# A change to a kernel

A Trainium2 kernel in Tile. Each change is traced through the code before it is run; then its result is given, and at the end why.

## The inputs

From the reference program:

~~~python
D_MODEL = 1024
BATCH = 1
SEQ = 256
DEPTH = 2
EPS = 1e-6
GLA_HEADS = 4
GLA_DK = 128
GLA_DV = 256
GLA_GATE_RANK = 16
GLA_GATE_TAU = 16.0
GLA_CHUNK = 64
GLA_PROJ = GLA_HEADS * (2 * GLA_DK + 2 * GLA_DV) + GLA_GATE_RANK
SWA_HEADS = 16
SWA_KV_HEADS = 4
SWA_GROUP = SWA_HEADS // SWA_KV_HEADS
SWA_HEAD_DIM = 64
SWA_WINDOW = 128
SWA_BLOCK = 128
ROT_DIM = SWA_HEAD_DIM // 4
ROPE_THETA = 500000.0
PEER_HEADS = 8
PEER_N_KEYS = 128
PEER_EXPERTS = PEER_N_KEYS * PEER_N_KEYS
PEER_TOPK = 16
PEER_QDIM = 256
PEER_BLOCK = 128
CHUNK = 64
Q_BLOCK = 128
D_FF = 4 * D_MODEL
A_HEADS = 4
A_DQK = 128
A_DV = D_MODEL // A_HEADS
B_HEADS = 8
B_NOPE = 128
B_ROPE = 64
B_VDIM = D_MODEL // B_HEADS
B_QLORA = 384
B_KVLORA = 256
ROPE_THETA_2 = 10000.0
N_A = DEPTH // 2
N_B = DEPTH - N_A
A_PROJ = A_HEADS * (2 * A_DQK + A_DV) + D_MODEL + 2 * A_HEADS
_drawn_inputs = setup_inputs
def setup_inputs(seed=0):
    out = dict(first_inputs(seed))
    for name, value in second_inputs(seed + 1).items():
        if name != "x":
            out[name + "_2"] = value
    return out
def setup_inputs(seed=0):
    import zlib
    import numpy as np
    out = dict(_drawn_inputs(seed))
    spreads = {}
    factors = {'norm_g': 3.314,
     'gla_b_g2': 4.359,
     'gla_norm_g': 7.062,
     'kv_mod_b': 6.407,
     'kv_norm_g': 8.0,
     'swa_sinks': 8.0,
     'mod_b_2': 2.682,
     'norm_g_2': 3.094,
     'a_head_norm_2': 8.0,
     'b_q_norm_2': 8.0,
     'kv_mod_b_2': 8.0,
     'kv_norm_2': 8.0,
     'kv_lora_norm_2': 8.0}
    for name, (base, spread) in spreads.items():
        noise = np.random.default_rng([zlib.crc32(name.encode()), seed]).standard_normal(out[name].shape)
        drawn = base * np.exp(spread * noise) if base else spread * noise
        out[name] = __import__('jax').numpy.asarray(drawn.astype(out[name].dtype))
    for name, factor in factors.items():
        out[name] = (out[name] * factor).astype(out[name].dtype)
    return out
~~~

## The kernel

This version passes the check below. Parts that the changes do not touch are left out, as marked.

~~~python
from collections import deque
from contextlib import ExitStack
import numpy as np
import concourse.bass as bass
import concourse.tile as tile
from concourse import act_sets, mybir
from concourse._compat import with_exitstack
F32 = mybir.dt.float32
F32R = mybir.dt.float32r
I32 = mybir.dt.int32
U32 = mybir.dt.uint32
AF = mybir.ActivationFunctionType
ALU = mybir.AluOpType
X = mybir.AxisListType.X
PSUM = bass.MemoryType.PSUM
TABLES = {n: i for i, n in enumerate(act_sets.set_names())}
T = 256
D = 1024
KD = D // 128
# ... lines 20 to 41 left out
):
    _cst(_n, _k)
def _constants():
    p = np.arange(128)
    f = np.arange(128)
    out = {}
    out["ident"] = np.eye(128)
    out["iota"] = np.tile(f, (128, 1))
    def rot(head, half):
        r = np.zeros((128, 128))
        for h in range(0, 128, head):
            for d in range(half):
                r[h + d, h + d + half] = -1.0
                r[h + d + half, h + d] = 1.0
        return r.T
    out["rot1"] = rot(64, 8)
    out["rot2"] = rot(64, 32)
    out["cmask"] = (p[:, None] <= f[None, :]) & (p[:, None] // 64 == f[None, :] // 64)
    swa = np.full((128, 384), NEG)
    swa[:, :128][p[:, None] >= f[None, :]] = 0.0
    m = np.arange(256)
    rel = p[:, None] + 128 - m[None, :]
    swa[:, 128:][(rel >= 0) & (rel < 128)] = 0.0
    out["swa"] = swa
    mla = np.full((128, 384), NEG)
    mla[:, :128][p[:, None] // 64 >= f[None, :] // 64] = 0.0
    mla[:, 128:][(128 + p[:, None]) // 64 >= m[None, :] // 64] = 0.0
    out["mla"] = mla
    sel = np.zeros((128, 4, 128))
    for h in range(4):
        sel[32 * h, h, :] = 1.0
    out["sel"] = sel.reshape(128, 512)
    return np.concatenate([out[n] for n in CONST if n != "_n"], 1).astype(np.float32)
def _inv_freqs():
    f = np.float32
    i1 = f(500000.0) ** (-np.arange(0, 16, 2, dtype=f) / f(16))
    i2 = f(10000.0) ** (-np.arange(0, 64, 2, dtype=f) / f(64))
    c1 = np.zeros(128, f)
    c2 = np.zeros(128, f)
    for h in range(0, 128, 64):
        c1[h:h + 8] = i1
        c1[h + 8:h + 16] = i1
        c2[h:h + 32] = i2
        c2[h + 32:h + 64] = i2
    return c1, c2
def _om(w):
    k, n = w.shape
    w = w.reshape(k // 128, 128, n // 128, 128)
    return [w[:, :, j].transpose(1, 0, 2).reshape(128, k) for j in range(n // 128)]
def _kom(w):
    k, n = w.shape
    b = w.reshape(k // 128, 128, n // 128, 128).transpose(1, 0, 2, 3).reshape(128, -1)
    return [b[:, i:i + 1024] for i in range(0, b.shape[1], 1024)]
def _km(w):
    return [w[k:k + 128] for k in range(0, w.shape[0], 128)]
def _pad(w, n):
    return np.concatenate([w, np.zeros((w.shape[0], n - w.shape[1]), w.dtype)], 1)
def _weight_chunks(a):
    c = []
    def zipped(*lists):
        return [x for group in zip(*lists) for x in group]
    w = a["gla_w_in"][0]
    c += zipped(_km(w[:, 2048:3072]), _km(w[:, 1024:2048]))
    c += _om(_pad(w[:, 3072:3088], 128))
    c += zipped(_om(w[:, 512:1024]), _om(w[:, :512]))
    c += _km(a["gla_w_out"][0])
    def peer(l):
        q = a["peer_w_q"][l]
        r = _kom(q[:, :384]) + _kom(q[:, 384:896]) + _om(q[:, 896:])
        u = a["peer_u"][l].reshape(128, 128, 8, 128)
        v = a["peer_v"][l].reshape(128, 128, 1024)
        r += [u[:, j].transpose(2, 1, 0).reshape(128, 1024) for j in range(128)]
        r += [v[:, j] for j in range(128)]
        return r
    c += peer(0)
    kv = a["kv_w"]
    c += _kom(kv)
    heads = []
    for j in range(8):
        lo = 8 * (j // 4) + j % 4
# ... lines 122 to 128 stand in the diff
        w1 = a["ffn_w1_2"][l]
        r = _kom(w1[:, :128 * GROUP])
        w1 = _om(w1)
        w2 = _km(a["ffn_w2_2"][l])
        r += w1[GROUP:LEAD]
        for j in range(32):
            r += w1[j + LEAD:j + LEAD + 1] + [w2[j]]
        return r
    w = a["a_w_in_2"][0]
    kq = [x for h in range(0, 512, 128) for x in (w[:, 512 + h:640 + h], w[:, h:h + 128])]
    c += _kom(np.concatenate([np.repeat(w[:, 3072:3080], 32, axis=1)] + kq[:2], 1))
    c += _km(w[:, 1024:2048])
    c += [x for m in kq[2:] for x in _om(m)]
    og = w[:, 2048:3072].reshape(4, 2, 128, 2, 512).transpose(3, 0, 2, 1, 4)
    c += [og[e, i].reshape(128, 1024) for e in range(2) for i in range(4)]
    c += _km(a["a_w_out_2"][0])
    c += ffn(0)
    wd = a["w_dkv_2"]
    c += _kom(np.concatenate([wd, wd[:, 256:320]], 1))
    c += _kom(a["b_w_qa_2"][0])
    wu = a["w_ukv_2"].reshape(256, 8, 256)
    kn = _om(wu[:, :, :128].reshape(256, 1024))
    c += [np.concatenate(kn[4 * i:4 * i + 4], 1) for i in range(2)]
    c += _km(wu[:, :, 128:].reshape(256, 1024))
    wb = a["b_w_qb_2"][0].reshape(384, 8, 192)
    for j in range(4):
        rope = np.concatenate([wb[:, 2 * j, 128:], wb[:, 2 * j + 1, 128:]], 1)
        c.append(np.concatenate(_om(rope) + _om(wb[:, 2 * j, :128]), 1))
        c += _om(wb[:, 2 * j + 1, :128])
    c += _km(a["b_w_o_2"][0])
    c += ffn(1)
    return c
def _widths():
    full = 1024
    w = [full] * (1 + 4 + 4 + 8 + 8 + 8)
    w += [full] * (16 + 128 + 128)
    w += [full] * (2 + 2 + 8 + 8)
    w += [full] * (16 + 128 + 128)
    w += [full] * (2 + 4 + 4 + 8 + 8 + 8 + 64)
    w += [full] * (3 + 3 + 2 + 2)
    w += [768, 384] * 4
    w += [full] * (8 + 64)
    return w
WIDTHS = _widths()
MOD_ORDER = []
def _mods(base, parts):
    for q in parts:
        MOD_ORDER.extend(range(base + 8 * q, base + 8 * q + 8))
for _k in range(8):
    MOD_ORDER.extend((8 + _k, _k))
_mods(0, (2, 4, 3, 5))
_mods(96, (1, 0))
_mods(48, (1, 0, 2, 4, 3, 5))
_mods(112, (1, 0, 2, 4, 3, 5))
_mods(208, (1, 0))
_mods(160, (1, 0, 2, 4, 3, 5))
def _mod_tiles(a):
    def rows(w):
        return w.T.reshape(-1, 128, D)
    every = [rows(a["mod_w"][0]), rows(a["mod_w"][1]), rows(a["kv_mod_w"]),
             rows(a["mod_w_2"][0]), rows(a["mod_w_2"][1]), rows(a["kv_mod_w_2"])]
    out = np.empty((224, 128, D), np.float32)
    starts = (0, 48, 96, 112, 160, 208)
    where = {n: i for i, n in enumerate(MOD_ORDER)}
    for s, r in zip(starts, every):
        for i in range(r.shape[0]):
            out[where[s + i]] = r[i]
    return out
def _columns(a):
    def col(v):
        return np.asarray(v).reshape(-1, 128).T
    i1, i2 = _inv_freqs()
    g = a["a_b_gates_2"][0]
    parts = {
        "modb": np.concatenate([col(a["mod_b"]), col(a["kv_mod_b"]), col(a["mod_b_2"]),
                                col(a["kv_mod_b_2"])], 1),
        "norm_g": col(a["norm_g"]), "kv_norm_g": col(a["kv_norm_g"]),
        "final_g": col(a["final_norm_g"]), "norm_g2": col(a["norm_g_2"]),
        "kv_norm2": col(a["kv_norm_2"]), "b_g2": col(a["gla_b_g2"]),
        "b_q_norm": col(a["b_q_norm_2"]), "kv_lora": col(a["kv_lora_norm_2"]),
# ... lines 209 to 214 left out
class Stream:
    RAW, HI, LO = 3, 3, 3
    def __init__(self, k, dram):
        self.k, self.nc, self.dram = k, k.nc, dram
        self.off = [0]
        for w in WIDTHS:
            self.off.append(self.off[-1] + 128 * w)
# ... lines 222 to 250 left out
    def next(self, budget=1400, prepare=True):
        i = self.at
        if prepare:
            self.prepare()
            self.k.pump(budget)
        self.at += 1
        return self.hi.pop(i), self.lo.pop(i)
class Region:
    def __init__(self, ap):
        self.ap, self.at, self.tags = ap, 0, {}
    def tile(self, shape, dtype, name=None, tag=None, bufs=1):
        n = int(np.prod(shape[1:]))
        key = tag or name
        if key not in self.tags:
            self.tags[key] = ([self.cut(n) for _ in range(bufs)], [0])
        tiles, at = self.tags[key]
        at[0] += 1
        t = tiles[at[0] % bufs]
        return t if dtype == F32 else t.bitcast(dtype)
# ... lines 270 to 273 left out
class Stats:
    def __init__(self, k, pool, dim, n, dst=None, tag=""):
        self.k, self.pool, self.dim, self.n, self.dst, self.tag = k, pool, dim, n, dst, tag
        self.seen, self.squares, self.ready, self.first = 0, deque(), deque(), True
        self.ss = k.pw([128, T])
    def add(self, src, scale=1.0):
        q = self.pool.tile([128, T], F32, name="sq", tag="sq" + self.tag, bufs=6)
        self.k.nc.scalar.activation(q, src, AF.Square, scale=scale)
        self.squares.append((self.seen, q))
        self.seen += 1
    def pairs(self, lag=0):
        while self.squares and self.squares[0][0] + lag < self.seen:
# ... lines 286 to 294 left out
            self.ready.append((i, q))
# ... lines 296 to 314 left out
class Fold:
    def __init__(self, k, pool, a, b, squares=None, name="xa", second=None, prep=()):
        self.k, self.a, self.second, self.prep = k, a, second, prep
# ... lines 318 to 321 left out
        if second is not None:
            self.stats.append(Stats(k, squares, D, KD, tag="2"))
# ... lines 324 to 329 left out
    def tile(self, d):
        nc, k = self.k.nc, self.k
        hi, lo = (t[:, d, :T] for t in self.x)
        a = self.a[:, d:d + 1]
        nc.scalar.activation(hi, k.x[:, d], AF.Copy, scale=a)
        for i, st in enumerate(self.stats):
            st.add(k.x[:, d], self.second[:, d:d + 1] if i else 1.0)
        self.end()
        self.late = lambda: nc.vector.scalar_tensor_tensor(lo, k.x[:, d], a, hi.bitcast(F32), op0=ALU.mult,
                                                           op1=ALU.subtract)
        if d % 2:
            for st in self.stats:
                st.pairs(2)
        k.prepare(self.prep, d)
# ... lines 344 to 358 left out
class Kernel:
    def __init__(self, ctx, tc, ins, out, dump=None, stop=None):
# ... lines 361 to 364 left out
        self.live = []
        self.later = ExitStack()
        self.dump_to, self.stop = dump or {}, stop
    def pump(self, budget):
        self.credit = min(self.credit + budget, 2 * budget)
        while self.credit > 0 and self.bg:
            cost = next(self.bg[0], None)
# ... lines 372 to 377 left out
        if self.mod_gen is not None:
            self.mod_due += self.mod_rate
            while self.mod_due >= 1 and self.mod_gen is not None:
                self.mod_due -= 1
                if next(self.mod_gen, None) is None:
# ... lines 383 to 385 left out
    def finish_mods(self):
        for _ in self.mod_gen or ():
            pass
        self.mod_gen = None
    def finish(self, gen):
        while gen in self.bg:
            for _ in self.bg[0]:
# ... lines 393 to 405 left out
    def pw(self, shape):
        return self.psum.tile(shape, F32, name="w", tag="w", bufs=4)
    def pacc(self):
        return [self.psum.tile([128, 512], F32, name="acc", tag="acc", bufs=4) for _ in range(4)]
# ... lines 410 to 418 left out
    def linear(self, out, x, chunk, n=KD, at=0):
        wh, wl = chunk
        for k in range(n):
            s = slice((at + k) * 128, (at + k + 1) * 128)
            self.mm3(out, (wh[:, s], wl[:, s]), (x[0][:, k], x[1][:, k]), k == 0, k == n - 1)
    def linears(self, outs, x, each=lambda: None):
        n = len(outs)
        for c in range(n):
            wh, wl = self.w.next()
            for k in range(8 * c // n, (8 * c + 7) // n + 1):
                js = [j for j in range(n) if 8 * c <= k * n + j < 8 * c + 8]
                for ws, xs in ((wh, x[0]), (wl, x[0]), (wh, x[1])):
                    for j in js:
                        i = k * n + j - 8 * c
                        self.nc.tensor.matmul(outs[j], ws[:, i * 128:(i + 1) * 128], xs[:, k],
                                              start=k == 0 and ws is wh and xs is x[0],
                                              stop=k == KD - 1 and xs is x[1], skip_group_check=True)
            each()
    def first_linears(self, outs, f):
        r = []
        left = [len(outs)]
        def each():
            left[0] -= 1
            if left[0] == 1:
                self.w.prepare()
                r.append(f.close())
        self.linears(outs, f.x, each)
        return r[0]
    def accumulate(self, acc, chunk, x, first, last, each=lambda d: None):
# ... lines 448 to 454 left out
    def tokens(self, acc, x, chunk, k, first, last):
        wh, wl = chunk
        for b in range(2):
            t = slice(b * 128, (b + 1) * 128)
            for (xs, ws, f, l) in ((0, 0, first, False), (0, 1, False, False), (1, 0, False, last)):
                for h in range(2):
                    s = slice(h * 512, (h + 1) * 512)
                    self.nc.tensor.matmul(acc[2 * b + h], x[xs][:, k, t], (wh, wl)[ws][:, s],
                                          start=f, stop=l, skip_group_check=True)
    def mods(self, lo, hi, pool, bufs, ahead=2, each=False, c=None):
# ... lines 465 to 477 left out
        for i in range(lo, hi):
# ... lines 479 to 481 left out
            self.nc.vector.scalar_tensor_tensor(t, t, 1.0, self.cact, op0=ALU.mult, op1=ALU.mult,
                                                accum_out=self.modc[:, n:n + 1])
            if each:
                self.nc.vector.tensor_add(self.modc[:, n:n + 1], self.modc[:, n:n + 1], self.col("modb", n))
            elif n % 8 == 7:
                self.nc.vector.tensor_add(self.modc[:, n - 7:n + 1], self.modc[:, n - 7:n + 1],
# ... lines 488 to 508 left out
    def gain(self, pool, sc, g, name):
        a = pool.tile([128, 8], F32, name=name, tag=name)
        self.nc.vector.scalar_tensor_tensor(a, self.modc[:, sc:sc + 8], 1.0, g, op0=ALU.add,
                                            op1=ALU.mult)
        return a
    def pair(self, pool, n, name, bufs=1):
# ... lines 515 to 523 left out
    def normed(self, pool, srcs, r, a, b, name, after=lambda d: None, prep=((0, 3, 3),)):
        nc = self.nc
        h = self.pair(pool, len(srcs), name) if isinstance(name, str) else name
        late = None
        for d, s in enumerate(srcs):
            late = self.normed_tile(pool, s, r, a[:, d:d + 1], None if b is None else b[:, d:d + 1], h, d, late)
            after(d)
            self.prepare(prep, d)
        late()
        return h
# ... lines 534 to 539 left out
    def columns(self, pool, r, name):
        p = self.pw([128, 2, 128])
# ... lines 542 to 563 left out
    def xs(self):
        return [self.x[:, d] for d in range(KD)]
    def split(self, pool, src, shape, name, bufs=2):
# ... lines 567 to 571 left out
    def evacuate(self, acc, dst):
        for i, (a, d) in enumerate(zip(acc, dst)):
            (self.nc.vector.tensor_copy if i % 2 else self.nc.scalar.copy)(d, a)
    def add_gated(self, acc, x, g, a, b, second=None, prep=()):
        self.folds = ExitStack()
        F = self.folds.enter_context(self.tc.tile_pool(name=f"fold{g}", bufs=1, side="right", reuse_waits="tile"))
        f = Fold(self, F, a, b, F, second=second, prep=prep)
        chunk = self.w.next(prepare=False)
        self.w.prepare(-1)
        f.shift()
        def each(d):
            self.nc.vector.scalar_tensor_tensor(self.x[:, d], self.part(acc, d), self.modc[:, g + d:g + d + 1],
# ... lines 584 to 588 left out
    def add_sandwich(self, pool, acc, x, g, gn):
        nc = self.nc
        gg = self.late.tile([128, 8], F32, name="gg", tag="gg")
        nc.vector.tensor_mul(gg, self.modc[:, g:g + 8], gn)
        y = self.late.tile([128, KD, T], F32, name="y", tag="y")
        chunk = self.w.next(prepare=False)
# ... lines 595 to 611 left out
    def refresh(self, s, between=lambda: None):
        y, r, _ = self.sandwich
# ... lines 614 to 617 left out
    def fold(self, pool, a, b, prep=()):
        f = Fold(self, pool, a, b, pool, prep=prep)
# ... lines 620 to 673 left out
    def rotate(self, pool, ps, rot, cos, sin, outs, xs=None):
        nc = self.nc
        if xs is None:
            xs = pool.tile([128, T], F32, name="rx", tag="rx", bufs=3)
            nc.scalar.copy(xs, ps)
        yield
        p = self.pw([128, T])
        nc.tensor.matmul(p, rot, xs, start=True, stop=True)
        t = pool.tile([128, T], F32, name="rt", tag="rt", bufs=2)
        nc.vector.tensor_mul(t, p, sin)
        nc.vector.tensor_mul(xs, xs, cos)
        for part, dst in outs:
            nc.vector.tensor_add(dst[part], xs[part], t[part])
        yield
    def run(self):
        nc, tc, ctx = self.nc, self.tc, self.ctx
        self.wpool = ctx.enter_context(tc.tile_pool(name="wpool", bufs=1))
        self.keep = ctx.enter_context(tc.tile_pool(name="keep", bufs=1))
        self.psum = ctx.enter_context(tc.tile_pool(name="psum", bufs=1, space=PSUM))
# ... lines 693 to 699 left out
        self.modc = self.keep.tile([128, 224], F32, name="modc")
# ... lines 701 to 720 left out
    def step(self):
        for g in list(self.live):
            try:
                next(g)
            except StopIteration:
                self.live.remove(g)
# ... lines 727 to 733 left out
    def head_out(self, o2, h, out, g):
        nc = self.nc
        p = self.pw([128, 2, T])
# ... lines 737 to 747 left out
    def states(self, kd, v, dec, S, width):
        nc = self.nc
        for n in range(3):
            p = self.pw([128, width])
# ... lines 752 to 765 left out
    def gla(self):
        with self.tc.tile_pool(name="gla", bufs=1, reuse_waits="tile") as P:
            self._gla(P)
    def _gla(self, P):
# ... lines 770 to 774 left out
        for _ in range(3):
            next(mods)
        w.load(2)
        self.r = self.rstd(P, self.xs(), D, self.act_c)
        h = self.pair(P, KD, "h")
        og, acc = [self.pw([128, 512]) for _ in range(4)], self.pacc()
        ga = P.tile([128, 8], F32, name="ga")
        for k in range(KD):
            next(mods)
            next(mods)
# ... lines 785 to 787 left out
            nc.vector.scalar_tensor_tensor(ga[:, k:k + 1], self.modc[:, 8 + k:9 + k], 1.0, self.col("norm_g", k),
                                           op0=ALU.add, op1=ALU.mult)
            w.high(2 * k + 1)
            low = self.normed_tile(P, self.x[:, k], self.r, ga[:, k:k + 1], self.modc[:, k:k + 1], h, k,
# ... lines 792 to 795 left out
            self.tokens(og, h, w.next(prepare=False), k, k == 0, k == KD - 1)
# ... lines 797 to 803 left out
            self.tokens(acc, h, w.next(prepare=False), k, k == 0, k == KD - 1)
# ... lines 805 to 840 left out
        def gates(i):
            s = slice(2 * i, 2 * i + 2)
            e1, e2, e3, bb = E1[:, s], E2[:, s], E3[:, s], b[:, s]
            z = self.pw([128, 2, T])
# ... lines 845 to 868 left out
        def head(hd):
# ... lines 870 to 874 left out
            pt = self.pw([128, 2, 128])
            for t in range(2):
                nc.tensor.transpose(pt[:, t], E3[:, hd, t * 128:(t + 1) * 128], self.ident)
            ps = self.pw([128, 2, 128])
# ... lines 879 to 892 left out
            po = self.pw([128, 2, 256])
# ... lines 894 to 906 left out
        acc = self.pacc()
        starts = {1: [gates(0)], 2: [gates(1)], 6: [head(0)], 7: [head(1)], 8: [head(2)], 9: [head(3)]}
        for n in range(19):
            if n == 7:
                self.mod_rate = 1.75
            if n < 9:
                p = self.pw([128, T])
                self.linear(p, h, w.next())
# ... lines 915 to 922 left out
            else:
                i = n - 12
                self.accumulate(acc, w.next(), (oT[0][:, i], oT[1][:, i]), i == 0, False)
            self.live += starts.get(n, [])
            self.step()
        self.finish_mods()
        self.add_gated(acc, (oT[0][:, 7], oT[1][:, 7]), 16, self.gain(P, 32, self.col("norm_g", 8, 8), "ua"),
                       self.modc[:, 24:32], prep=())
    def peer(self, l):
        nc, tc, w = self.nc, self.tc, self.w
        base = 48 * l
        with tc.tile_pool(name=f"peer{l}", bufs=1, reuse_waits="tile") as Q, ExitStack() as first:
            AG = [None, Q.tile([128, 128 - self.NA, T], F32, name="AG")]
            with tc.tile_pool(name=f"peeru{l}", bufs=1, reuse_waits="tile") as P:
                self._peer_u(P, AG, l, base, first)
            with tc.tile_pool(name=f"peerv{l}", bufs=1, reuse_waits="tile") as P:
# ... lines 939 to 941 left out
                for j in range(127):
# ... lines 943 to 947 left out
                    if j == self.NA + 14:
# ... lines 949 to 957 left out
                        if l == 0:
                            scratch = [AG[1][:, i] for i in range(3)]
                            scratch[0] = scratch[0].bitcast(I32)
                            self.bg.append(self.rope("inv1", *self.rotary, scratch))
                    self.accumulate(acc, w.next(), wp.pop(j), j == 0, False)
                self.finish_mods()
                self.tables("natural_log_exp_and_others")
                if l == 0:
                    a = self.gain(P, 104, self.col("kv_norm_g", 0, 8), "na")
                    self.add_gated(acc, wp.pop(127), base + 40, a, self.modc[:, 96:104], prep=((0, 4, 4),))
                else:
                    a = self.gain(P, 120, self.col("norm_g2", 0, 8), "na")
                    nc.vector.tensor_mul(a, a, self.col("final_g", 0, 8))
                    self.add_gated(acc, wp.pop(127), base + 40, a, self.modc[:, 112:120],
                                   root, prep=((0,3,4),))
# ... lines 973 to 975 left out
    def _peer_u(self, P, AG, l, base, front):
# ... lines 977 to 1014 left out
        def topk_head(hd):
# ... lines 1016 to 1029 left out
            for n, (s, b) in enumerate(each):
# ... lines 1031 to 1033 left out
            for n, (s, b) in enumerate(each):
# ... lines 1035 to 1037 left out
            for n, (s, b) in enumerate(each):
                nc.vector.tensor_reduce(IS[:, b, s, hd], eq[:, n], axis=X, op=ALU.add)
            yield 1350
        def topk_end():
# ... lines 1042 to 1055 left out
            for b in range(2):
                p = self.pw([128, 3, 128])
# ... lines 1058 to 1065 left out
        acc = self.pacc()
# ... lines 1067 to 1107 left out
        def query(i, p, r=None):
            q = Z.tile([128, T], F32, "q", bufs=4)
            if r is None:
                nc.scalar.copy(q, p)
            else:
                self.folded(R, p, r, q)
            yield
            ps = self.pw([128, 2, 128])
            for b in range(2):
                nc.tensor.matmul(ps[:, b], q[:, b * 128:(b + 1) * 128], sk[:, i % 2], start=True, stop=True)
            nc.scalar.copy(S[:, :, i // 2, i % 2], ps)
            if i % 2:
                self.bg.append(topk_head(i // 2))
                if i == 15:
                    self.bg.append(TK)
            yield
        TK, PL = topk_end(), place()
        outs = [self.pw([128, T + 2]) for _ in range(3)]
        r = self.first_linears(outs, self.f)
        self.folds.close()
        self.later.close()
        AG[0] = front.enter_context(tc.tile_pool(name=f"first{l}", bufs=1, side="right", reuse_waits="tile")
                                    ).tile([128, self.NA, T], F32, name="AGf")
        def first(d):
            if 0 <= d < 0 + 3:
                self.live.append(query(d - 0, outs[d - 0], r))
                next(self.live[-1])
        self.normed(R, self.xs(), r, a, self.modc[:, base + 24:base + 32], h, first, ((0,1,3),(1,4,6)))
        outs = [b[:, :T] for b in acc]
        self.linears(outs, h)
        for i, p in enumerate(outs):
            self.live.append(query(3 + i, p))
        self.step()
        for i in range(7, 16):
            p = self.pw([128, T])
            if i == 9:
                self.tables("gelu_and_others")
            self.linear(p, h, w.next(1800))
            self.live.append(query(i, p))
            self.step()
        def evac(j, p):
            n = done["tokens"]
            if n < T:
                nc.scalar.activation(self.ag(AG, j)[:, n:], p[:, n:], AF.Gelu)
            if n:
                ge = P.tile([128, T], F32, name="ge", tag="ge", bufs=2)
                nc.scalar.activation(ge[:, :n], p[:, :n], AF.Gelu)
                ag = self.ag(AG, j)
                nc.vector.tensor_mul(ag[:, :n], ag[:, :n], ge[:, :n])
            done["tiles"] = j + 1
        prev = None
        for j in range(128):
            if j == 90:
                self.finish(TK)
            if TK not in self.bg and not self.live and PL is not None:
                if next(PL, None) is None:
                    PL = None
            ch = w.next()
            p = self.pw([128, T])
            self.linear(p, h, ch)
            self.step()
            if prev is not None:
                evac(*prev)
            prev = (j, p)
        evac(*prev)
        for _ in PL or ():
            pass
    def swa(self):
        with self.tc.tile_pool(name="swa", bufs=1, reuse_waits="tile") as P:
            self._swa(P)
    def _swa(self, P):
        nc, w = self.nc, self.w
        rot = self.const("rot1", P)
        mask = self.const("swa", P)
        kz = P.tile([128, 4, T], F32, name="kz")
        nc.gpsimd.memset(kz, 0.0)
        vz = P.tile([128, 4, 2, 128], F32, name="vz")
        nc.gpsimd.memset(vz, 0.0)
        a2 = self.gain(P, 56, self.col("norm_g", 16, 8), "qa")
        f = self.f
# ... lines 1188 to 1194 stand in the diff
        vs = P.tile([128, 2, T], F32, name="vs")
        def keys(i):
            self.folded(P, outs[i], r, ks[:, i])
            yield
            yield from self.rotate(P, None, rot, cos, sin, [(slice(0, 64), kz[:, 2 * i]),
                                                            (slice(64, 128), kz[:, 2 * i + 1])], ks[:, i])
        def values(i):
            self.folded(P, outs[2 + i], r, vs[:, i])
            yield
            p = self.pw([128, 2, 128])
            for b in range(2):
                nc.tensor.transpose(p[:, b], vs[:, i, b * 128:(b + 1) * 128], self.ident)
            for g in range(2):
                c = slice(64 * g, 64 * g + 64)
                nc.scalar.copy(vz[:, 2 * i + g, :, c], p[:, :, c])
            yield
        self.live += [keys(0), keys(1), values(0), values(1)]
        oT = self.pair(P, 8, "oT")
        def attend(j, p):
            q = P.tile([128, T], F32, name="q", tag="q", bufs=4)
            yield from self.rotate(P, p, rot, cos, sin, [(slice(0, 128), q)])
            sm = P.tile([128, 2, 384], F32, name="sm", tag="sm", bufs=4)
            st = P.tile([128, 2, 12], F32, name="st", tag="st", bufs=4)
            kv = 2 * (j // 4)
            heads = (8 * (j // 4) + j % 4, 8 * (j // 4) + j % 4 + 4)
            for e in range(2):
                ps = self.pw([128, 384])
                nc.tensor.matmul(ps[:, 0:128], q[:, 0:128], kz[:, kv + e, 0:128], start=True, stop=True)
                nc.tensor.matmul(ps[:, 128:384], q[:, 128:256], kz[:, kv + e], start=True, stop=True)
                nc.vector.scalar_tensor_tensor(sm[:, e], ps, 0.125, mask, op0=ALU.mult, op1=ALU.add)
            yield from self.softmax(P, sm, st, [self.col("sinks", hd) for hd in heads])
            pT = yield from self.transposed(P, sm)
            po = self.pw([128, T])
            for e in range(2):
                nc.tensor.matmul(po[:, :128], vz[:, kv + e, 0], pT[e][:, 0], start=e == 0, stop=e == 1)
            for e in range(2):
                nc.tensor.matmul(po[:, 128:], vz[:, kv + e, 0], pT[e][:, 1], start=e == 0, stop=False)
# ... lines 1232 to 1251 stand in the diff
                       self.gain(P, 80, self.col("norm_g", 24, 8), "ua"), self.modc[:, 72:80], prep=())
    def softmax(self, P, sm, st, sinks):
        nc = self.nc
        rm = st[:, :, 0:3]
        parts = [(e, b, (slice(0, 128), slice(128, 384))[b]) for e in range(2) for b in range(2)]
        nc.vector.tensor_reduce(rm, sm.rearrange("p e (m k) -> p e m k", m=3), axis=X, op=ALU.max)
        nc.vector.tensor_tensor(rm[:, :, 1:2], rm[:, :, 1:2], rm[:, :, 2:3], op=ALU.max)
        if sinks is not None:
            for e in range(2):
                nc.vector.tensor_scalar(rm[:, e, 0:2], rm[:, e, 0:2], sinks[e], None, op0=ALU.max)
            for e in range(2):
                nc.vector.tensor_scalar(st[:, e, 8:10], rm[:, e, 0:2], sinks[e], -1.0, op0=ALU.subtract,
                                        op1=ALU.mult)
        nc.vector.tensor_scalar(st[:, :, 4:6], rm[:, :, 0:2], -1.0, None, op0=ALU.mult)
        yield
        for e, b, s in parts:
            nc.scalar.activation(sm[:, e, s], sm[:, e, s], AF.Exp, bias=st[:, e, 4 + b:5 + b],
                                 accum_out=st[:, e, 6 + b:7 + b])
        if sinks is not None:
            nc.scalar.activation(st[:, :, 8:10], st[:, :, 8:10], AF.Exp)
            nc.vector.tensor_add(st[:, :, 6:8], st[:, :, 6:8], st[:, :, 8:10])
        nc.vector.reciprocal(st[:, :, 10:12], st[:, :, 6:8])
        yield
        for e, b, s in parts:
            nc.scalar.activation(sm[:, e, s], sm[:, e, s], AF.Copy, scale=st[:, e, 10 + b:11 + b])
        yield
    def transposed(self, P, sm):
        nc, out = self.nc, []
        for e in range(2):
            pt = self.pw([128, 3, 128])
            for m in range(3):
                nc.tensor.transpose(pt[:, m], sm[:, e, m * 128:(m + 1) * 128], self.ident)
            t = P.tile([128, 3, 128], F32, name="pT", tag="pT", bufs=4)
            nc.scalar.copy(t, pt)
            out.append(t)
        yield
        return out
    def final_norm(self):
        for d in range(KD):
            self.nc.vector.scalar_tensor_tensor(self.x[:, d], self.x[:, d], self.col("final_g", d), self.r,
                                                op0=ALU.mult, op1=ALU.mult)
            yield 700
    def mlstm(self):
        with self.tc.tile_pool(name="mlstm", bufs=1, reuse_waits="tile") as P, ExitStack() as later:
            self._mlstm(P, later)
    def _mlstm(self, P, later):
        nc, w = self.nc, self.w
        H = 4
        cmask = self.const("cmask", P)
        sel = self.const("sel", P)
        reset = P.tile([128, 4, 64], F32, name="reset")
        nc.gpsimd.memset(reset, 1.0)
        nc.gpsimd.memset(reset[:, :, 0:1], 0.0)
        low = P.tile([128, 4, 64], F32, name="low")
        nc.gpsimd.memset(low, 0.0)
        nc.gpsimd.memset(low[:, :, 0:1], -3.0e38)
        kd = P.tile([128, H, 2, 2, 128], F32, name="kd")
        nc.gpsimd.memset(kd, 0.0)
        qz = P.tile([128, H, 2, 2, 128], F32, name="qz")
        nc.gpsimd.memset(qz, 0.0)
        v = P.tile([128, 2, H, 258], F32, name="v")
        nc.gpsimd.memset(v[:, :, :, 256:258], 1.0)
        mp = P.tile([128, 5], F32, name="mp")
        nc.gpsimd.memset(mp, 0.0)
        ip = P.tile([128, 4, 64], F32, name="ip")
        fp = P.tile([128, 4, 64], F32, name="fp")
        flat = lambda t: t.rearrange("p c s -> p (c s)")
        ks = P.tile([128, H, T], F32, name="ks")
        qs = P.tile([128, H, T], F32, name="qs")
        A = P.tile([128, 4, 64], F32, name="A")
        B = P.tile([128, 4, 64], F32, name="B")
        rows = P.tile([128, 2, 4, 64], F32, name="rows")
        M, W = rows[:, 0], rows[:, 1]
        three = P.tile([128, 2, 4, 64], F32, name="three")
        wk, fl = three[:, 0], three[:, 1]
        cc = P.tile([128, 3, 2, H], F32, name="cc")
        ss = P.tile([128, H, 2], F32, name="ss")
        rr = P.tile([128, H, 2], F32, name="rr")
        dn = P.tile([128, H, 2], F32, name="dn")
        dec = P.tile([128, H, 4], F32, name="dec")
        def gates():
# ... lines 1333 to 1354 left out
            for i, t in enumerate((A, wk, fl)):
                p = self.pw([128, 2, 128])
# ... lines 1357 to 1360 left out
        def head(hd):
            pb = self.pw([128, 512])
# ... lines 1363 to 1375 left out
            pt = self.pw([128, 2, 128])
            for t in range(2):
                nc.tensor.transpose(pt[:, t], ks[:, hd, t * 128:(t + 1) * 128], self.ident)
            ps = self.pw([128, 2, 128])
# ... lines 1380 to 1393 left out
            po = [self.pw([128, 258]) for _ in range(2)]
# ... lines 1395 to 1419 left out
        outs = [self.pw([128, T + 2]) for _ in range(2)]
        outs += [self.psum.tile([128, 512], F32, name="acc", tag="acc", bufs=4)[:, :T + 2] for _ in range(2)]
# ... lines 1422 to 1442 left out
        h = self.normed(P, self.xs(), r, a, self.modc[:, 112:120], "h", products)
# ... lines 1444 to 1446 left out
        acc = self.pacc()
        for k in range(KD):
            self.tokens(acc, h, w.next(), k, k == 0, k == KD - 1)
            if k == 0:
                self.start_mods(self.mods(186, 200, P, 3, 2, c="c2"), 0.7)
            if k == 1:
                self.live.append(gates())
            self.step()
# ... lines 1455 to 1457 left out
        for n in range(6):
            p = self.pw([128, T])
            self.linear(p, h, w.next())
# ... lines 1461 to 1465 left out
            if n in starts:
                self.live.append(starts.pop(n))
            self.step()
        for e in range(2):
            acc = [self.psum.tile([128, 512], F32, name="acc", tag="acc", bufs=4) for _ in range(2)]
            for c in range(4):
                wh, wl = w.next()
                for kk in range(2):
                    k, s = 2 * c + kk, slice(512 * kk, 512 * kk + 512)
                    for b in range(2):
                        t = slice(b * 128, (b + 1) * 128)
                        for m, (x, y) in enumerate(((0, wh), (0, wl), (1, wh))):
                            nc.tensor.matmul(acc[b], h[x][:, k, t], y[:, s], start=k == 0 and m == 0,
                                             stop=k == KD - 1 and m == 2, skip_group_check=True)
                self.step()
# ... lines 1481 to 1484 left out
            self.live += [gated(2 * e), gated(2 * e + 1)]
        acc = self.pacc()
        for i in range(7):
            self.accumulate(acc, w.next(), (oT[0][:, i], oT[1][:, i]), i == 0, False)
            self.step()
        assert not self.live
        self.finish_mods()
        self.add_sandwich(P, acc, (oT[0][:, 7], oT[1][:, 7]), 112 + 16, self.col("norm_g2", 8, 8))
    def ffn(self, l):
        nc, w = self.nc, self.w
        base = 112 + 48 * l
        with self.tc.tile_pool(name=f"ffn{l}", bufs=1, reuse_waits="tile") as P:
            a = self.gain(P, base + 32, self.col("norm_g2", 32 * l + 16, 8), "fa")
            f = self.fold(P, a, self.modc[:, base + 24:base + 32], ((1,4,6),))
            def square(p):
# ... lines 1500 to 1505 left out
                y.append((h, l))
# ... lines 1507 to 1509 left out
            outs = [self.pw([128, T + 2]) for _ in range(3)]
            outs.append(self.psum.tile([128, 512], F32, name="acc", tag="acc", bufs=4)[:, :T + 2])
            r = self.first_linears(outs, f)
            y = deque()
            def linear():
                p = self.pw([128, T + 2])
                self.linear(p, f.x, w.next())
                return p
            live = [square(p) for p in outs]
            for n in (0, 1, 0, 0):
                next(live[n])
            w.prepare()
            for n in (1, 1, 2, 3, 2, 3, 2, 3):
                next(live[n])
            def up():
                p = linear()
                w.high(w.at + w.HI)
                up = square(p)
                next(up)
                next(up)
                return up
            for j in range(31):
# ... lines 1532 to 1537 left out
                chunk = w.next()
                if j + LEAD < 32:
                    next(last)
# ... lines 1541 to 1543 left out
            if l == 1:
                self.sandwich[2](5, 6, 7)
                for i, d in enumerate((0, 2, 4, 6)):
# ... lines 1547 to 1549 left out
    def mla(self):
        with self.tc.tile_pool(name="mla", bufs=1, reuse_waits="tile") as P:
            self._mla(P)
    def _mla(self, P):
# ... lines 1554 to 1559 left out
        a2 = self.gain(P, 168, self.col("norm_g2", 32, 8), "qa")
        f = self.fold(P, a1, self.modc[:, 208:216], ())
# ... lines 1562 to 1564 left out
        f2 = Fold(self, P, a2, self.modc[:, 160:168], name="xb", prep=())
# ... lines 1566 to 1572 left out
        outs2 = [self.pw([128, T + 2]) for _ in range(2)] + banks[3:]
# ... lines 1574 to 1585 left out
        self.live.append(parts())
        self.linears(outs2, f2.x, self.step)
# ... lines 1588 to 1592 left out
        for i in range(2):
            ch = w.next()
            for j in range(2):
                p = self.psum.tile([128, 2, T], F32, name="acc", tag="acc", bufs=4)
                for e in range(2):
                    self.linear(p[:, e], cn, ch, 2, 4 * j + 2 * e)
                k = 4 * i + 2 * j
                nc.vector.tensor_tensor(kn[:, k:k + 2], p, rk[:, None, :].to_broadcast([128, 2, T]), op=ALU.mult)
            self.step()
        for j in range(3):
            self.folded(P, outs2[j], r, qa[:, j])
# ... lines 1604 to 1608 left out
        acc = self.pacc()
        for k in range(2):
            self.tokens(acc, cn, w.next(), k, k == 0, k == 1)
# ... lines 1612 to 1615 left out
        def attend(j, p, q2):
            qr = P.tile([128, T], F32, name="qr", tag="qr", bufs=3)
            yield from self.rotate(P, p, rot, cos, sin, [(slice(0, 128), qr)])
            sm = P.tile([128, 2, 384], F32, name="sm", tag="sm", bufs=4)
            st = P.tile([128, 2, 12], F32, name="st", tag="st", bufs=4)
            for e in range(2):
                hd = 2 * j + e
                ps = self.pw([128, 384])
                nc.tensor.matmul(ps[:, 0:128], q2[:, e, 0:128], kn[:, hd, 0:128], start=True, stop=False)
                nc.tensor.matmul(ps[:, 0:128], qr[:, 0:128], kr[:, e, 0:128], start=False, stop=True)
                nc.tensor.matmul(ps[:, 128:384], q2[:, e, 128:256], kn[:, hd], start=True, stop=False)
                nc.tensor.matmul(ps[:, 128:384], qr[:, 128:256], kr[:, e], start=False, stop=True)
                for b, s in enumerate((slice(0, 128), slice(128, 384))):
                    nc.vector.scalar_tensor_tensor(sm[:, e, s], ps[:, s], rqc[:, b:b + 1], mask[:, s],
                                                   op0=ALU.mult, op1=ALU.add)
            yield from self.softmax(P, sm, st, None)
            pT = yield from self.transposed(P, sm)
            for e in range(2):
                hd = 2 * j + e
                s = slice(hd * 128, (hd + 1) * 128)
                po = self.pw([128, T])
                nc.tensor.matmul(po[:, :128], v[:, 0, s], pT[e][:, 0], start=True, stop=True)
                nc.tensor.matmul(po[:, 128:], v[:, 0, s], pT[e][:, 1], start=True, stop=False)
                nc.tensor.matmul(po[:, 128:], v[:, 1, s], pT[e][:, 2], start=False, stop=True)
                nc.scalar.copy(oT[0][:, hd], po)
                nc.vector.tensor_sub(oT[1][:, hd], po, oT[0][:, hd].bitcast(F32))
            yield
        for j in range(4):
            q2 = P.tile([128, 2, T], F32, name="q2", tag="q2", bufs=3)
            ch = w.next()
            pr = self.pw([128, T])
            self.linear(pr, qn, ch, 3, 0)
            p = self.pw([128, T])
            self.linear(p, qn, ch, 3, 3)
            self.live.append(attend(j, pr, q2))
            self.step()
# ... lines 1652 to 1654 left out
            p = self.pw([128, T])
            self.linear(p, qn, w.next(), 3, 0)
# ... lines 1657 to 1660 left out
            self.step()
        acc = self.pacc()
        for j in range(7):
            self.accumulate(acc, w.next(), (oT[0][:, j], oT[1][:, j]), j == 0, False)
            self.step()
        assert not self.live
# ... lines 1667 to 1697 left out
~~~

## The check

Each version is built for the chip and then run in the instruction-level simulator with its race detector on. The run must end, and the outputs must be finite and agree with the reference within bounds. A version can fail by a data race, a semaphore race, a deadlock, NaN or inf, wrong values, a read of memory that it has not written, or a refusal by the build. The simulator fills memory that was never written with NaN and refuses most reads of bytes that still belong to an earlier tile. Tile gives a tile its slot at its first write; tiles of one tag take their slots in the order in which the code first writes them, while other ready work may be reordered; a deadlock over slots is found when the kernel is built.

## Change 1, to the kernel above

~~~diff
--- before.py
+++ after.py
@@ -122,7 +122,7 @@
         heads += [lo, lo + 4]
     wq = a["swa_w_q"][0].reshape(D, 16, 64)[:, heads].reshape(D, D)
     wo = a["swa_w_out"][0].reshape(16, 64, D)[heads].reshape(D, D)
-    c += _kom(wq[:, :256]) + _om(wq[:, 256:])
+    c += _kom(wq[:, :384]) + _om(wq[:, 384:])
     c += _km(wo)
     c += peer(1)
     def ffn(l):
@@ -1188,7 +1188,7 @@
         outs = [self.pw([128, T + 2]) for _ in range(3)]
         outs.append(self.psum.tile([128, 512], F32, name="acc", tag="acc", bufs=4)[:, :T + 2])
         r = self.first_linears(outs, f)
-        h = self.normed(P, self.xs(), r, a2, self.modc[:, 48:56], "h")
+        h = self.normed(P, self.xs(), r, a2, self.modc[:, 48:56], "h", prep=((0,3,3),))
         self.folds.close()
         cos, sin = self.rotary
         ks = P.tile([128, 2, T], F32, name="ks")
@@ -1232,20 +1232,22 @@
                 nc.tensor.matmul(po[:, 128:], vz[:, kv + e, 1], pT[e][:, 2], start=False, stop=e == 1)
             nc.scalar.copy(oT[0][:, j], po)
             nc.vector.tensor_sub(oT[1][:, j], po, oT[0][:, j].bitcast(F32))
-            yield
-        outs2 = [self.psum.tile([128, T], F32, name="acc", tag="acc", bufs=4) for _ in range(2)]
+        outs2 = [self.psum.tile([128, T], F32, name="acc", tag="acc", bufs=4) for _ in range(3)]
         self.linears(outs2, h, self.step)
-        self.live += [attend(j, p) for j, p in enumerate(outs2)]
+        self.live += [attend(j, p) for j, p in enumerate(outs2[:2])]
         self.step()
+        p = outs2[2]
         acc = self.pacc()
-        for n in range(2, 15):
+        for n in range(3, 15):
             if n < 8:
-                p = self.pw([128, T])
-                self.linear(p, h, w.next())
-                self.live.append(attend(n, p))
+                q = self.pw([128, T])
+                self.linear(q, h, w.next())
             else:
                 i = n - 8
                 self.accumulate(acc, w.next(), (oT[0][:, i], oT[1][:, i]), i == 0, False)
+            if n < 9:
+                self.live.append(attend(n - 1, p))
+                p = q
             self.step()
         assert not self.live
         self.add_gated(acc, (oT[0][:, 7], oT[1][:, 7]), 48 + 16,
~~~

### Trace

1. The hunks in order.
 - `_weight_chunks`: the SWA query weights become `_kom` of 384 columns plus `_om` of 640.
 - `normed(..., prep=((0,3,3),))` in `_swa`: weight preparation only.
 - In `attend`, the last `yield` goes, so the generator has one segment fewer.
 - `outs2` takes 3 PSUM tiles of tag `acc` (bufs 4) instead of 2.
 - `self.live` starts `attend` for `outs2[:2]`, and `p = outs2[2]`.
 - The loop runs n = 3..14 instead of 2..14. Projection n goes to `q` (tag `w`, bufs 4), and `attend(n - 1, p)` starts one trip later, for n up to 8.

2. Does the chunk stream still line up? `_kom` of 1024 x 384 gives 8 x 3 blocks of 128, which is 3072 columns and 3 chunks of 1024. `_om` of 640 columns gives 5 chunks. The total is 8, as with 2 + 6, and `_widths` still has 8 full entries there. The kernel consumes 3 in `linears` and 5 for n = 3..7, which is also 8. The stream lines up.

3. Does `linears` with n = 3 place its blocks correctly?
 - c = 0 takes block index 3k + j from 0 to 7: k = 0 and 1 whole, k = 2 with j = 0, 1.
 - c = 1 takes 8..15: k = 2 with j = 2, k = 3 and 4 whole, k = 5 with j = 0.
 - c = 2 takes 16..23: k = 5 with j = 1, 2, then k = 6 and 7.
 `_kom` orders blocks by k, then j, matching `i = k * n + j - 8 * c`. `start` is true only for k = 0 with `wh` and `x[0]`, once per output. Each output has its own `acc` tile, and two live tiles never share a bank. The values are right.

4. The `prep` argument equals the default in `def normed(..., prep=((0, 3, 3),))`. That hunk changes nothing.

5. PSUM slots of tag `acc`: `outs` used one, `outs2` uses three, and `pacc()` then names four that are first written at n = 8. By then `outs2[0]` and `outs2[1]` have been copied out by `nc.scalar.copy(xs, ps)` in the step before the loop, and `outs2[2]` in the step at n = 3. The four slots can be freed ahead of the accumulators.

6. Tag `w`: `q` from trip n is read only in the step of trip n + 1, while `q` of trip n + 1 is also live. That pins two of four slots. The other users (`p`, `ps`, `pt`, `po`) are each consumed soon after being written. Slots come from a free pool, so the held tiles alone do not close a cycle.

7. Segments of `attend`, counted by yields. `rotate` has two: after the copy, and after the adds. `softmax` has three. `transposed` has one. With the last `yield` gone that makes six yields and seven segments:
 - 1: copy out of PSUM
 - 2: rotation
 - 3: scores and maxima
 - 4: exponentials
 - 5: scaling
 - 6: transposes
 - 7: `po`, then `nc.scalar.copy(oT[0][:, j], po)` and the `tensor_sub` into `oT[1][:, j]`.
 `oT[:, j]` is therefore written in the seventh `next`.

8. Does the tail fit? `attend(7)` is appended at n = 8 before `self.step()`, so its segments 1..7 run at n = 8..14. Segment 7 now ends in StopIteration, so `self.live.remove(g)` empties the list at n = 14. `assert not self.live` holds, which is what removing the `yield` bought. The count also agrees with the old code: `attend(7)` from n = 7 with seven yields needed eight steps, 7..14.

9. Middle heads: for j = 2..6, `attend(j)` begins at n = j + 1, and its segment 7 runs in the step of n = j + 7. The accumulate for `i = j` is in trip n = j + 8. Head 2 is written at n = 9 and read at n = 10. These fit.

10. Heads 0 and 1 start differently. They enter `live` after `linears` has returned, so the three steps inside `linears` do not advance them; those run `keys` and `values`. Their steps are:
 - the lone `self.step()` after the append: segment 1
 - n = 3: 2
 - n = 4: 3
 - n = 5: 4
 - n = 6: 5
 - n = 7: 6
 - n = 8: 7

 The old loop also had n = 2, so segment 7 came at n = 7. Dropping that trip removes one step, while the reader stays at n = 8.

11. Is the read at n = 8 before or after that step? In trip n = 8, `i = 0`, and `self.accumulate(acc, w.next(), (oT[0][:, 0], oT[1][:, 0]), True, False)` is called first. Only then come `attend(7)` and `self.step()`. So the matmuls of trip 8 read `oT[0][:, 0]` and `oT[1][:, 0]` before the instructions that write them are traced. Head 1 is written in the same step and read at n = 9, in time.

12. Could something advance head 0 earlier? `w.next()` calls `prepare` and `pump`, and the printed part of `pump` walks `self.bg`, not `self.live`. The body of `accumulate` is left out, but its `each` defaults to a lambda doing nothing here. The loop of `step` gives one `next` per generator, and step 8's old count of eight agrees with that. The body of `pair` is left out; the printed `oT` writes are only those in `attend`.

13. Does dependency tracking rescue the read? Tile derives edges from the order of the code: a read preceding the write becomes a write-after-read, so the write waits for the read. No earlier write exists for the read to wait on. At that point no printed line has written any part of `oT`, whose slot would be taken only at its first write.

14. Ranking. The weights, banks, final assertion and middle heads hold. The early read of `oT[:, 0]` is certain on every schedule, because it lies in program order. Its bytes are unwritten or an earlier tile's, so a read of unwritten memory is the expected first report. NaN reaching the output, or a build error over a tile with no write, are lesser possibilities.

Verdict before the run: it reads memory that it has not written, or goes out of bounds (chance of passing: 4 in 100).

### Result

The version read memory that it had not written, or went out of bounds.

~~~text
RuntimeError: Attempt to read data for sbuf tensor oTh_12728 (id: 1612) accessed memory that's potentially conflicting with
  - AG_1469 (line 935, id: 223)
~~~

## Trying a fix

Step 11 found it: `oTh_12728` (id 1612) is likely the high half of `oT`, read by trip 8 before head 0's write, over bytes of `AG_1469` (id 223, its line 935). Dropping trip n = 2 cost one step; heads 0 and 1 need it back before the loop.

~~~diff
--- before.py
+++ after.py
@@ -1237,4 +1237,5 @@
         self.live += [attend(j, p) for j, p in enumerate(outs2[:2])]
         self.step()
+        self.step()
         p = outs2[2]
         acc = self.pacc()
~~~

Heads 0 and 1 now run segments 1 and 2 before the loop and 3 to 7 at n = 3..7, so `oT[:, 0]` is written one trip before its read at n = 8. Heads 2 to 7 keep their steps, and the list still empties at n = 14. `kz` and `vz` are complete after the three steps in `linears`. The wider gap to head 2 lowers pressure on `sm` and `pT`. The main risk left is the slots of tag `w`, with two projections held. Chance of passing: 90 in 100.

The patched version passed the check.

The patched version passed, so the added step cures the fault; it was not run on a chip. Of heads 0 and 1, only head 0 needed the step back: without it, head 1's column is written in trip 8 and read in trip 9, as step 11 says. The pass does not test the forecast's remark on `sm` and `pT`, nor each hunk alone. Segment 2 of heads 0 and 1 now precedes projection 3's trip. An extra `self.step()` between trips 7 and 8 would also put the copies before the read; that place was not run.

## Why change 1 failed

The order of the code decides: a read traced before the write of its value gets no edge to that write from Tile, and the check refuses most reads of bytes that still belong to an earlier tile, here that of trip 8's matmuls. Before the change, the step of trip n = 2 protected head 0's column. A chip would likely be harmed (not run): matmuls traced before the copy would take stale bytes as head 0's output.

The trace in hindsight. The forecast was right. Steps 10 and 11 decided it, and both hold. Recounting gives seven segments, three chunks in `linears`, five more for n = 3 to 7, and heads 2 to 6 and 7 timed as steps 8 and 9 say. Step 12 rested partly on the left-out bodies of `accumulate`, `pair` and `prepare` and on left-out lines of `pump`; the result fits its reading. That `oTh_12728` is half of this `oT` is read from its name, and the pass agrees with it. The message settles step 14's open choice: the bytes were an earlier tile's, and neither NaN nor a build error was reported. The patched version, which changes only the step count, passed.

To carry over. When a loop over generators starts later, or work moves out of it, count the `next` calls each generator gets before its output's first reader, separately for those started before the loop, and note whether the reader precedes `self.step()` in its trip.
